# A change to a kernel

A Trainium2 kernel in Tile. Each change is traced through the code before it is run; then its result is given, and at the end why.

## The inputs

From the reference program:

~~~python
D_MODEL = 1024
BATCH = 1
SEQ = 256
DEPTH = 2
HEAD_DIM = 64
NSA_HEADS = 8
NSA_KV_HEADS = 2
NSA_GROUP = NSA_HEADS // NSA_KV_HEADS
RET_HEADS = 8
CMP_BLOCK = 32
CMP_STRIDE = 16
CMP_HIDDEN = 256
SEL_BLOCK = 64
N_SELECT = 16
N_LOCAL_SEL = 2
WINDOW = 512
Q_BLOCK = 128
RET_CHUNK = 128
D_FF = 3584
N_EXPERTS = 8
TOP_K = 2
PLE_DIM = 256
EPS = 1e-6
NEG_INF = -1e30
BIG = 1e9
N_DENSE = (DEPTH + 1) // 2
N_MOE = DEPTH // 2
NSA_Q_COLS = NSA_HEADS * HEAD_DIM
NSA_KV_COLS = NSA_KV_HEADS * HEAD_DIM
NSA_GATE_COLS = 3 * NSA_HEADS
RET_COLS = RET_HEADS * HEAD_DIM
SPLIT_SIZES = (NSA_Q_COLS,) + (NSA_KV_COLS,) * 6 + (NSA_GATE_COLS,) + (RET_COLS,) * 4
IN_COLS = NSA_Q_COLS + 6 * NSA_KV_COLS + NSA_GATE_COLS + 4 * RET_COLS
MIX_WIDTH = NSA_Q_COLS + RET_COLS
kernel_name = "hybrid_nsa_retention_moe_ple"
_drawn_inputs = setup_inputs
def setup_inputs(seed: int = 0) -> dict:
    key = jax.random.key(seed)
    k = jax.random.split(key, 21)
    nrm = lambda kk, shape, scale: jax.random.normal(kk, shape, jnp.float32) * scale
    gain = lambda kk, shape: 1.0 + 0.01 * jax.random.normal(kk, shape, jnp.float32)
    return {
        "x": nrm(k[0], (BATCH, SEQ, D_MODEL), 1.0),
        "p": nrm(k[1], (DEPTH, BATCH, SEQ, PLE_DIM), 1.0),
        "w_in": nrm(k[2], (DEPTH, D_MODEL, IN_COLS), D_MODEL ** -0.5),
        "w_out": nrm(k[3], (DEPTH, MIX_WIDTH, D_MODEL), MIX_WIDTH ** -0.5),
        "g_mix": gain(k[4], (DEPTH, D_MODEL)),
        "g_ffn": gain(k[5], (DEPTH, D_MODEL)),
        "g_ple": gain(k[6], (DEPTH, D_MODEL)),
        "g_final": gain(k[7], (D_MODEL,)),
        "cmp_pos": nrm(k[8], (DEPTH, 2, CMP_BLOCK, HEAD_DIM), 0.1),
        "cmp_w1": nrm(k[9], (DEPTH, 2, CMP_BLOCK, HEAD_DIM, CMP_HIDDEN), (CMP_BLOCK * HEAD_DIM) ** -0.5),
        "cmp_w2": nrm(k[10], (DEPTH, 2, CMP_HIDDEN, HEAD_DIM), CMP_HIDDEN ** -0.5),
        "ret_gn": gain(k[11], (DEPTH, RET_COLS)),
        "ffn_gate": nrm(k[12], (N_DENSE, D_MODEL, D_FF), D_MODEL ** -0.5),
        "ffn_up": nrm(k[13], (N_DENSE, D_MODEL, D_FF), D_MODEL ** -0.5),
        "ffn_down": nrm(k[14], (N_DENSE, D_FF, D_MODEL), D_FF ** -0.5),
        "moe_router": nrm(k[15], (N_MOE, D_MODEL, N_EXPERTS), D_MODEL ** -0.5),
        "moe_gate": nrm(k[16], (N_MOE, N_EXPERTS, D_MODEL, D_FF), D_MODEL ** -0.5),
        "moe_up": nrm(k[17], (N_MOE, N_EXPERTS, D_MODEL, D_FF), D_MODEL ** -0.5),
        "moe_down": nrm(k[18], (N_MOE, N_EXPERTS, D_FF, D_MODEL), D_FF ** -0.5),
        "ple_proj": nrm(k[19], (DEPTH, PLE_DIM, D_MODEL), PLE_DIM ** -0.5),
        "ple_gate": nrm(k[20], (DEPTH, D_MODEL, D_MODEL), D_MODEL ** -0.5),
    }
def setup_inputs(seed=0):
    import zlib
    import numpy as np
    out = dict(_drawn_inputs(seed))
    spreads = {}
    factors = {'g_ple': 200.0, 'g_final': 188.901, 'ret_gn': 10.033, 'g_ffn': 5.103, 'cmp_pos': 3.239}
    for name, (base, spread) in spreads.items():
        noise = np.random.default_rng([zlib.crc32(name.encode()), seed]).standard_normal(out[name].shape)
        drawn = base * np.exp(spread * noise) if base else spread * noise
        out[name] = __import__('jax').numpy.asarray(drawn.astype(out[name].dtype))
    for name, factor in factors.items():
        out[name] = (out[name] * factor).astype(out[name].dtype)
    return out
~~~

## The kernel

This version passes the check below. Parts that the changes do not touch are left out, as marked.

~~~python
from contextlib import ExitStack
import numpy as np
import concourse.bass as bass
import concourse.tile as tile
from concourse import mybir
from concourse._compat import with_exitstack
F32 = mybir.dt.float32
F32R = mybir.dt.float32r
I32 = mybir.dt.int32
AF = mybir.ActivationFunctionType
ALU = mybir.AluOpType
AX = mybir.AxisListType
S, D, FF, NE, PLE = 256, 1024, 3584, 8, 256
DEPTH = 2
KC = D // 128
NT = S // 128
FCH = FF // 512
# ... lines 18 to 24 stand in the diff
    c = {}
    c["ident"] = np.eye(128, dtype=np.float32)
    p = np.arange(128)[:, None]
    k = np.arange(256)[None, :]
    dist = (128 + p - k).astype(np.float64)
# ... lines 30 to 62 left out
    c["tri"] = (np.arange(128)[:, None] < np.arange(128)[None, :]).astype(np.float32)
    c["slots"] = np.broadcast_to(np.arange(128, dtype=np.float32)[None], (128, 128)).copy()
    e = np.arange(8)
    c["tie"] = np.broadcast_to((e[None, :] < e[:, None]).astype(np.float32).reshape(1, 64), (128, 64)).copy()
    names = ("ident", "qscale", "slopes", "cdist", "cmask", "comb", "vmask", "dist", "tri", "slots", "tie")
    small = {n: c.pop(n) for n in names}
    c["pack"] = np.concatenate([small[n] for n in names], axis=1)
    at, o = {}, 0
    for n in names:
        at[n] = (o, o + small[n].shape[1])
# ... lines 73 to 75 left out
def trunk(ctx: ExitStack, tc: tile.TileContext, a, cst, at, out, stop=None):
# ... lines 77 to 79 left out
    base = ctx.enter_context(tc.tile_pool(name="base", bufs=1))
    rawp = ctx.enter_context(tc.tile_pool(name="rawp", bufs=RAWS))
    hip = ctx.enter_context(tc.tile_pool(name="hip", bufs=PARTS))
    lop = ctx.enter_context(tc.tile_pool(name="lop", bufs=PARTS))
    nrm = ctx.enter_context(tc.tile_pool(name="nrm", bufs=1))
    small = ctx.enter_context(tc.tile_pool(name="small", bufs=2))
    psw = ctx.enter_context(tc.tile_pool(name="psw", bufs=4, space=bass.MemoryType.PSUM))
    psa = ctx.enter_context(tc.tile_pool(name="psa", bufs=4, space=bass.MemoryType.PSUM))
    def bank(n=512):
        w = psw.tile([128, 512], F32, name="w")
        return w
# ... lines 91 to 93 left out
    h = base.tile([128, NT, D], F32, name="h")
    pack = base.tile([128, cst["pack"].shape[1]], F32, name="pack")
    K = {n: pack[:, o0:o1] for n, (o0, o1) in at.items()}
    ident = K["ident"]
# ... lines 98 to 103 stand in the diff
        N.gains()
        for n in range(2):
            N.half(0, n)
    def rest_in(N):
        nc.sync.dma_start(h[:, 1], a["x"][0, 128:256, :])
        for n in range(2):
            N.half(1, n)
        nc.sync.dma_start(pack[:, 128:], cst["pack"][:, 128:])
        rows = nrm.tile([128, 128], F32, name="junk")
        nc.vector.memset(rows, 0.0)
        nc.scalar.dma_start(rows[0:8], a["ret_gn"].rearrange("i (c p) -> (i c) p", p=128))
        nc.scalar.dma_start(rows[8:72], a["cmp_pos"].rearrange("i k (j a) d -> (i k j) (a d)", a=2))
        return rows
    def transpose_rows(rows):
# ... lines 118 to 123 stand in the diff
        v = raw[:, :n].rearrange("p (a b) -> p a b", b=shape[1])
        nc.sync.dma_start(v, src)
        return raw, v
    def split(raw, shape, step=1):
        n = shape[0] * shape[1]
        hi = hip.tile([128, 2048], F32R, name="hi")
        lo = lop.tile([128, 2048], F32R, name="lo")
        for j in range(2 // step):
            c = slice(j * step * n // 2, (j + 1) * step * n // 2)
            nc.scalar.copy(hi[:, c], raw[:, c])
            nc.vector.tensor_tensor(lo[:, c], raw[:, c], hi[:, c].bitcast(F32), op=ALU.subtract)
        return tuple(x[:, :n].rearrange("p (a b) -> p a b", b=shape[1]) for x in (hi, lo))
    def weights(src, shape, pool=rawp, step=1):
        raw, _ = load(src, shape, pool)
        return split(raw, shape, step)
    def part(w, kk, cols=slice(None)):
        return pair(w, slice(None), kk, cols)
# ... lines 141 to 148 left out
    def pair(x, *ix):
        return x[0].__getitem__(ix), x[1].__getitem__(ix)
    def rsqrt(v, n):
# ... lines 152 to 155 left out
        nc.vector.tensor_scalar(x, v, EPS, None, op0=ALU.add)
        nc.vector.tensor_scalar(it, x.bitcast(I32), 1, None, op0=ALU.arith_shift_right)
        nc.vector.tensor_scalar(y.bitcast(I32), it, -1.0, float(0x5f3759df), op0=ALU.mult, op1=ALU.add)
        for _ in range(3):
            nc.vector.tensor_tensor(w, y, y, op=ALU.mult)
            nc.vector.scalar_tensor_tensor(w, w, -0.5, x, op0=ALU.mult, op1=ALU.mult)
            nc.vector.scalar_tensor_tensor(y, w, 1.5, y, op0=ALU.add, op1=ALU.mult)
        return y
    class Norm:
        def __init__(self, src):
            self.src = src
            self.g = nrm.tile([128, D], F32, name="gb")
            self.x = None
            self.ss = small.tile([128, NT, 2], F32, name="ss")
# ... lines 170 to 181 stand in the diff
            self.lo = nrm.tile([128, KC, S], F32R, name="xlo")
            return self.hi, self.lo
        def tile(self, t):
            q = slice(t * 128, (t + 1) * 128)
            for b in range(KC // 4):
                p = bank()
                for j in range(4):
                    k = 4 * b + j
                    nc.tensor.transpose(p[:, j * 128:(j + 1) * 128], self.x[:, t, k * 128:(k + 1) * 128], ident)
                pv = p.rearrange("p (k s) -> p k s", k=4)
                ks = slice(4 * b, 4 * b + 4)
                nc.scalar.copy(self.hi[:, ks, q], pv)
                nc.vector.tensor_tensor(self.lo[:, ks, q], pv, self.hi[:, ks, q].bitcast(F32), op=ALU.subtract)
        def factors(self, t, times=()):
            x, y, w, v = (small.tile([128, 1], F32, name="r1_" + c) for c in "xywv")
            it = small.tile([128, 1], I32, name="r1_i")
            ss = self.ss[:, t]
            nc.vector.scalar_tensor_tensor(x, ss[:, 0:1], EPS, ss[:, 1:2], op0=ALU.add, op1=ALU.add)
            nc.vector.tensor_scalar(it, x.bitcast(I32), 1, None, op0=ALU.arith_shift_right)
            nc.vector.tensor_scalar(y.bitcast(I32), it, -1.0, float(0x5f3759df), op0=ALU.mult, op1=ALU.add)
            nc.vector.scalar_tensor_tensor(w, y, y, x, op0=ALU.mult, op1=ALU.mult)
            nc.vector.scalar_tensor_tensor(y, w, -3.0, y, op0=ALU.add, op1=ALU.mult)
            nc.vector.scalar_tensor_tensor(w, y, y, x, op0=ALU.mult, op1=ALU.mult)
            nc.vector.scalar_tensor_tensor(v, w, -40.0 / 3.0, w, op0=ALU.add, op1=ALU.mult)
            nc.vector.scalar_tensor_tensor(y, v, 80.0, y, op0=ALU.add, op1=ALU.mult)
            r = small.tile([128, 1 + len(times)], F32, name=f"r{t}")
            for j, c in enumerate((1.0,) + tuple(times)):
                nc.vector.tensor_scalar(r[:, j:j + 1], y, c * -3.0 / 256.0, None, op0=ALU.mult)
            return [r[:, j:j + 1] for j in range(1 + len(times))]
    def along(rs):
        p = bank()
        for t in range(NT):
            d = small.tile([128, 128], F32, name="diag")
            nc.vector.tensor_scalar(d, ident, rs[t], None, op0=ALU.mult)
            nc.tensor.matmul(p[:, t * 128:(t + 1) * 128], ones, d, start=True, stop=True)
        R = nrm.tile([128, S], F32, name="R")
        nc.vector.tensor_copy(R, p[:, 0:S])
        return R
    def to_pair(pool, src, shape, name, bufs=None):
        hi = pool.tile(shape, F32R, name=name + "h", bufs=bufs)
        lo = pool.tile(shape, F32R, name=name + "l", bufs=bufs)
        nc.scalar.copy(hi, src)
        nc.vector.tensor_tensor(lo, src, hi.bitcast(F32), op=ALU.subtract)
        return hi, lo
    def accumulate(src, nk, lhs, finish, early=None, loaded=()):
        po = [[acc(), acc()] for t in range(NT)]
        nu = nk // 2
        def one(t, n, u, kk, w):
            k = 2 * u + kk
            mm3(po[t][n], lhs(k, t), part(w, kk, slice(n * 512, (n + 1) * 512)),
                start=(k == 0), stop=(k == nk - 1))
        held = []
        for u in range(nu):
            w = split(loaded[u], (2, 1024)) if u < len(loaded) else weights(src(u), (2, 1024))
# ... lines 236 to 253 left out
    def residual(N, rs=None):
        def finish(t, n, p):
            hs = h[:, t, n * 512:(n + 1) * 512]
# ... lines 257 to 262 left out
    def mixer(i, pool, N, after, between, then):
        x = N.begin()
        N.tile(0)
# ... lines 266 to 285 left out
        for t in range(NT):
            o = bank()
            proj(w, [(o, slice(0, 512), t, True)])
            if t == 0:
                between()
                N.tile(1)
# ... lines 292 to 332 left out
        for kv in range(2):
# ... lines 334 to 344 left out
            nc.scalar.copy(b, pu[:, 0:256])
            us.append(b)
        w = cols(1536, 280)
        pv = [acc(), acc()]
        jobs = [(pv[t][:, 0:280], slice(0, 280), t, True) for t in range(NT)]
        proj(w, jobs, (0,))
        pt = bank()
        for kv in range(2):
            for c in range(2):
                o = (kv * 2 + c) * 32
                nc.tensor.matmul(pt[:, o:o + 32], us[kv][:, c * 128:(c + 1) * 128], K["comb"], start=True, stop=True)
# ... lines 356 to 360 left out
        for t in range(NT):
            nc.vector.tensor_scalar(vsw[:, t].rearrange("p b c -> p (b c)"), pv[t][:, 0:256], rs[t], None, op0=ALU.mult)
            nc.scalar.activation(gates[:, t], pv[t][:, 256:280], AF.Exp, scale=f[t][1])
        nc.vector.tensor_scalar(gates, gates, 1.0, None, op0=ALU.add)
        nc.vector.reciprocal(gates, gates)
        gv = gates.rearrange("p t (b g r) -> p t b r g", b=3, g=2)
        pc = bank()
# ... lines 368 to 377 left out
        pvr = bank()
        hr = pool.tile([128, 2, 4, 32], F32, name="hr")
        nc.vector.tensor_copy(hr, hid[:, 1, :, None, :].to_broadcast([128, 2, 4, 32]))
        for c in range(2):
            nc.tensor.matmul(pvr[:, 0:64], hr[:, c].rearrange("p r n -> p (r n)"), w2[:, 1, c, :],
                             start=(c == 0), stop=(c == 1))
# ... lines 384 to 390 stand in the diff
                nc.tensor.matmul(ps[:, t * 128 + c * 32:t * 128 + c * 32 + 32], qT[:, c, t * 128:(t + 1) * 128],
                                 kcz, start=True, stop=True)
        lc = pool.tile([128, NT, 4, 2, 16], F32, name="hr")
        for t in range(NT):
            nc.vector.tensor_tensor(lc[:, t].rearrange("p c g n -> p (c g) n"),
                                    ps[:, t * 128:(t + 1) * 128].rearrange("p (h n) -> p h n", n=16),
                                    K["cdist"][:, None, t * 16:(t + 1) * 16].to_broadcast([128, 8, 16]), op=ALU.add)
        mc = pool.tile([128, 16], F32, name="mc")
        lcv = lc.rearrange("p t c g n -> p (t c g) n")
        nc.vector.tensor_tensor(lcv, lcv, K["slopes"][:, :, None].to_broadcast([128, 16, 16]), op=ALU.mult)
        nc.vector.tensor_reduce(mc, lcv, axis=AX.X, op=ALU.min)
        nc.vector.tensor_tensor(lcv, lcv, mc[:, :, None].to_broadcast([128, 16, 16]), op=ALU.subtract)
        nc.scalar.activation(lcv, lcv, AF.Exp, scale=-1.0)
        cm = K["cmask"].rearrange("p (t n) -> p t n", n=16)
# ... lines 405 to 408 left out
        nc.vector.tensor_reduce(sc, lcv, axis=AX.X, op=ALU.add)
# ... lines 410 to 415 left out
        for t in range(NT):
            nk = 128 * (t + 1)
            po = acc()
            pov = po.rearrange("p (c q) -> p c q", c=4)
            for bi, br in enumerate((2, 1)):
                for g in range(2):
                    P = pool.tile([128, 4, nk], F32, name="P", bufs=3)
                    mn = small.tile([128, 4], F32, name="mn")
                    sm = small.tile([128, 4], F32, name="sm")
                    for c2 in range(2):
# ... lines 426 to 431 left out
                        for j in range(2):
                            c = 2 * c2 + j
                            nc.vector.tensor_tensor_reduce(P[:, c], plv[:, j], K["dist"][:, 256 - nk:256], slope(g, c),
                                                           3e38, ALU.add, ALU.min, mn[:, c:c + 1])
                            nc.scalar.activation(P[:, c], P[:, c], AF.Exp, bias=mn[:, c:c + 1], scale=-1.0,
                                                 accum_out=sm[:, c:c + 1])
                    nc.vector.tensor_scalar(sm, sm, 1e-30, None, op0=ALU.max)
                    nc.vector.reciprocal(sm, sm)
                    nc.vector.tensor_tensor(sm, sm, gv[:, t, br, :, g], op=ALU.mult)
                    for c in range(4):
                        nc.vector.tensor_scalar(P[:, c], P[:, c], sm[:, c:c + 1], None, op0=ALU.mult)
                    for kc in range(t + 1):
                        pp = acc()
                        for c in range(4):
                            nc.tensor.transpose(pp[:, c * 128:(c + 1) * 128], P[:, c, kc * 128:(kc + 1) * 128], ident)
                        pT = pool.tile([128, 512], F32, name="pT", bufs=2)
                        if (g + kc) % 2:
                            nc.vector.tensor_copy(pT, pp)
                        else:
                            nc.scalar.copy(pT, pp)
                        nc.tensor.matmul(po[g * 64:(g + 1) * 64, :], vsw[:, kc, br - 1, g * 64:(g + 1) * 64], pT,
                                         start=(bi == 0 and kc == 0), stop=False, tile_position=(0, 64 * g),
                                         skip_group_check=True)
            if t == 0:
# ... lines 456 to 469 stand in the diff
                    for c in range(4)])
        qrT = pool.tile([128, 4, S], F32, name="qrT")
        for c2 in range(2):
            nc.scalar.copy(qrT[:, 2 * c2:2 * c2 + 2].rearrange("p c s -> p (c s)"), wb[c2])
        wk = cols(2328, 512)
        wb = [bank(), bank()]
        proj_t(wk, [(wb[c // 2][:, (c % 2) * 256:(c % 2 + 1) * 256], slice(c * 128, (c + 1) * 128), c % 2 == 0)
                    for c in range(4)])
        krT = nrm.tile([128, 4, S], F32, name="gb")
        for c2 in range(2):
            nc.scalar.copy(krT[:, 2 * c2:2 * c2 + 2].rearrange("p c s -> p (c s)"), wb[c2])
        wg_ = cols(2840, 512)
        wb = [bank(), bank()]
        jobs = [(wb[t], slice(0, 512), t, True) for t in range(2)]
        proj(wg_, jobs, (0,))
        proj(wg_, jobs, (1,), qk)
        sg = pool.tile([128, NT, 512], F32, name="qT")
        for t in range(NT):
            th = pool.tile([128, 512], F32, name="th")
            nc.scalar.activation(th, wb[t], AF.Tanh, scale=f[t][2])
            nc.vector.scalar_tensor_tensor(sg[:, t], th, 1.0, wb[t], op0=ALU.add, op1=ALU.mult)
        dec = nrm.tile([128, 2048], F32, name="xn")
# ... lines 492 to 513 left out
        for t in range(NT):
            p = acc()
            for hd in range(8):
                c, s = hd // 2, hd % 2
                e = slice(hd * 64, hd * 64 + 64)
# ... lines 519 to 523 left out
            nc.vector.tensor_reduce(mu, pw, axis=AX.X, op=ALU.add)
            nc.vector.tensor_scalar(mu, mu, 1.0 / 64, None, op0=ALU.mult)
            ce = cens[:, t]
            nc.vector.tensor_tensor(ce, pw, mu[:, :, None].to_broadcast([128, 8, 64]), op=ALU.subtract)
            sq = pool.tile([128, 8, 64], F32, name="th")
            nc.scalar.activation(sq, ce, AF.Square, scale=f[t][3])
            nc.vector.tensor_reduce(var[:, t], sq, axis=AX.X, op=ALU.add)
            cen.append(ce)
# ... lines 532 to 538 stand in the diff
        for t in range(NT):
            ce = cen[t]
            ri = rsqrt(var[:, t], 8)
            nc.vector.tensor_scalar(ri, ri, rs[t], f[t][2], op0=ALU.mult, op1=ALU.mult)
            nc.vector.tensor_tensor(ce, ce, ri[:, :, None].to_broadcast([128, 8, 64]), op=ALU.mult)
            cf = ce.rearrange("p h e -> p (h e)")
            nc.vector.tensor_tensor(cf, cf, sg[:, t], op=ALU.mult)
            p = bank()
            for c in range(4):
                nc.tensor.transpose(p[:, c * 128:(c + 1) * 128], cf[:, c * 128:(c + 1) * 128], ident)
            pw = p.rearrange("p (c q) -> p c q", c=4)
            q = slice(t * 128, (t + 1) * 128)
            for c in range(4):
                g = gT[:, 4 * i + c:4 * i + c + 1]
                nc.scalar.activation(mr_[0][:, c, q], pw[:, c], AF.Copy, scale=g)
                nc.vector.scalar_tensor_tensor(mr_[1][:, c, q], pw[:, c], g, mr_[0][:, c, q].bitcast(F32),
                                               op0=ALU.mult, op1=ALU.subtract)
        for _ in prod:
            pass
    def dense(i, pool, keep, N, after):
        x = N.begin()
        N.tile(0)
        N.tile(1)
# ... lines 562 to 564 left out
        wd = a["ffn_down"][f].rearrange("(k p) n -> p k n", p=128)
        def up(m):
            pb = {}
            for nm, src in (("g", wg), ("u", wu)):
                pb[nm] = [bank(), bank()]
                for u in range(2):
                    w = weights(src[:, 4 * u:4 * u + 4, m * 512:(m + 1) * 512], (4, 512))
                    for c in range(4):
                        o = pb[nm][c // 2][:, (c % 2) * 256:(c % 2 + 1) * 256]
                        for kk in range(4):
                            mm3(o, part(w, kk, slice(c * 128, (c + 1) * 128)),
                                pair(x, slice(None), 4 * u + kk), start=(u == 0 and kk == 0 and c % 2 == 0),
# ... lines 577 to 579 left out
            hs = []
            for c2 in range(2):
                sg = pool.tile([128, 512], F32, name="fs", bufs=2)
                nc.vector.tensor_tensor(sg.rearrange("p (c s) -> p c s", c=2), pb["g"][c2].rearrange("p (c s) -> p c s", c=2),
                                        R[0][:, None, :].to_broadcast([128, 2, S]), op=ALU.mult)
                nc.scalar.activation(sg, sg, AF.Silu)
                pr = pool.tile([128, 512], F32, name="fp", bufs=2)
                nc.vector.tensor_tensor(pr, sg, pb["u"][c2], op=ALU.mult)
                hs.append(to_pair(pool, pr, [128, 512], "fh", bufs=4))
            return hs
        H, rs, R = {}, [], []
        def scales():
            rs.extend(N.factors(t)[0] for t in range(NT))
            R.append(along(rs))
        def lhs(k, t):
            o = (k % 2) * 256 + t * 128
            return pair(H[k // 4][(k // 2) % 2], slice(None), slice(o, o + 128))
        down = accumulate(lambda u: wd[:, 2 * u:2 * u + 2, :], 4 * FCH, lhs, residual(after(), rs))
        for m in range(FCH):
            H[m] = up(m)
            if m:
                next(down)
                next(down)
        pp = ple_proj(i, pool, keep)
# ... lines 604 to 618 stand in the diff
            for n in range(2):
                o = bank()
                for kk in range(2):
                    mm3(o, pair(pT, slice(None), slice(kk * 256 + t * 128, kk * 256 + (t + 1) * 128)),
                        part(w, kk, slice(n * 512, (n + 1) * 512)), start=(kk == 0), stop=(kk == 1))
                nc.scalar.activation(pp[:, t, n * 512:(n + 1) * 512], o, AF.Copy, scale=0.5)
        return pp
    def ple(i, pool, N, pp, after, loaded=()):
        x = N.begin()
        N.tile(0)
        nxt = after()
        rs = []
        def second():
            N.tile(1)
            rs.extend(N.factors(t, (0.5,)) for t in range(NT))
        wg = a["ple_gate"][i].rearrange("(k p) n -> p k n", p=128)
        def finish(t, n, p):
            g = pool.tile([128, 512], F32, name="pg", bufs=2)
            nc.scalar.activation(g, p, AF.Tanh, scale=rs[t][1])
            nc.vector.scalar_tensor_tensor(g, g, 1.0, pp[:, t, n * 512:(n + 1) * 512], op0=ALU.add, op1=ALU.mult)
            hs = h[:, t, n * 512:(n + 1) * 512]
            nc.vector.tensor_tensor(hs, hs, g, op=ALU.add)
            nxt.half(t, n)
# ... lines 642 to 648 stand in the diff
        rs = []
# ... lines 650 to 660 stand in the diff
        sel = pool.tile([128, NT, NE], F32R, name="sel")
        lg = pool.tile([128, NT, NE], F32, name="lg")
        lT = rp.tile([NE, S], F32, name="lT")
        tie = K["tie"].rearrange("p (e f) -> p e f", f=NE)
        plt = bank()
        for t in range(NT):
            q = slice(t * 128, (t + 1) * 128)
            xt = []
            for b in range(KC // 4):
                p = bank()
# ... lines 671 to 683 stand in the diff
            rk = rp.tile([128, NE], F32, name="rk", bufs=2)
            mine = lg[:, t, :, None].to_broadcast([128, NE, NE])
            other = lg[:, t, None, :].to_broadcast([128, NE, NE])
            nc.vector.tensor_tensor(c1, other, mine, op=ALU.is_gt)
            nc.vector.tensor_tensor(c2, other, mine, op=ALU.is_equal)
            nc.vector.tensor_tensor(c2, c2, tie, op=ALU.mult)
            nc.vector.tensor_tensor(c1, c1, c2, op=ALU.add)
            nc.vector.tensor_reduce(rk, c1, axis=AX.X, op=ALU.add)
            nc.vector.tensor_scalar(sel[:, t], rk, 1.5, None, op0=ALU.is_lt)
            pp = bank()[:, 0:NE]
            nc.tensor.matmul(pp, tri[:, 0], sel[:, t], start=True, stop=(t == 0))
            if t:
# ... lines 696 to 701 stand in the diff
        def weigh():
            gate = gates[:, :, :, 0]
            mx = pool.tile([128, NT], F32, name="mx")
            nc.vector.tensor_reduce(mx, lg, axis=AX.X, op=ALU.max)
            nc.vector.tensor_tensor(gate, lg, mx[:, :, None].to_broadcast([128, NT, NE]), op=ALU.subtract)
            nc.scalar.activation(gate, gate, AF.Exp)
            nc.vector.tensor_tensor(gate, gate, sel.bitcast(F32), op=ALU.mult)
            nc.vector.tensor_reduce(mx, gate, axis=AX.X, op=ALU.add)
            nc.vector.reciprocal(mx, mx)
            nc.vector.tensor_tensor(gate, gate, mx[:, :, None].to_broadcast([128, NT, NE]), op=ALU.mult)
            for t in range(NT):
                nc.vector.tensor_copy(gates[:, t, :, 1], rs[t].to_broadcast([128, NE]))
            ov = pool.tile([128, NT * NE], F32, name="ov")
            nc.vector.tensor_scalar(ov, pos.rearrange("p t e -> p (t e)"), CAP - 0.5, None, op0=ALU.is_gt)
            ov1 = pool.tile([128, 1], F32, name="ov1")
            nc.vector.tensor_reduce(ov1, ov, axis=AX.X, op=ALU.add)
            pov = bank()
            nc.tensor.matmul(pov[:, 0:1], ones, ov1, start=True, stop=True)
            nc.vector.tensor_copy(ovi, pov[:, 0:1])
        wg, wu = (a[n][f].rearrange("e (k p) n -> e p k n", p=128) for n in ("moe_gate", "moe_up"))
        wd = a["moe_down"][f].rearrange("e (k p) n -> e p k n", p=128)
        def experts(shift, xp, raws, nb):
            def select(e2):
                sm = xp.tile([128, NT, 2, 128], F32R, name="selm")
                for t in range(NT):
                    for j in range(2):
                        e = 2 * e2 + j
                        if shift:
                            nc.vector.tensor_scalar(sm[:, t, j], K["slots"], float(shift), pos[:, t, e:e + 1],
                                                    op0=ALU.add, op1=ALU.is_equal)
                        else:
# ... lines 733 to 746 stand in the diff
                    for t in range(NT):
                        nc.tensor.matmul(p[:, 2 * j:2 * j + 2], sm[:, t, j].bitcast(F32), gates[:, t, 2 * e2 + j],
# ... lines 749 to 754 stand in the diff
                    p = bank()
                    for kk in range(2):
                        k = 2 * k2 + kk
                        for t in range(NT):
                            nc.tensor.matmul(p[:, kk * 256:(kk + 1) * 256], src[:, t, k * 128:(k + 1) * 128],
                                             sm[:, t].rearrange("p j s -> p (j s)"), start=(t == 0), stop=(t == NT - 1))
                    pk = p.rearrange("p (k j s) -> p k j s", k=2, j=2)
                    for j in range(2):
                        dst = xg[j][v][:, 2 * k2:2 * k2 + 2]
                        nc.scalar.copy(dst, pk[:, :, j])
            def column(src, e, m, xg):
                o = bank()
                for u in range(2):
                    w = weights(src[e, :, 4 * u:4 * u + 4, m * 512:(m + 1) * 512], (4, 512), raws, 2)
                    for kk in range(4):
                        k = 4 * u + kk
                        mm3(o, pair(xg[e % 2], slice(None), k), part(w, kk), start=(k == 0), stop=(k == KC - 1))
                return o
            def turn(sg):
# ... lines 774 to 809 stand in the diff
                for k2 in range(KC // 2):
# ... lines 811 to 831 stand in the diff
                    og = column(wg, e, m, G[3])
# ... lines 833 to 852 stand in the diff
            experts(0, xp, rawp, 2)
        def overflow():
            flag = nc.values_load(ovi[0:1, 0:1], min_val=0, max_val=128 * NT * NE)
# ... lines 856 to 861 stand in the diff
            nc.sync.dma_start(out[0, t * 128:(t + 1) * 128, :], h[:, t])
    def row(name, i):
        return a[name][i:i + 1, :]
# ... lines 865 to 870 stand in the diff
            return box[key]
        return make
    for i in range(DEPTH):
        loaded = ()
        with tc.tile_pool(name="mixp", bufs=1) as pool:
            N = box["mix"]
            mixer(i, pool, N, later("ffn", row("g_ffn", i)),
                  (lambda: rows.append(rest_in(N))) if i == 0 else lambda: None,
# ... lines 879 to 881 left out
        with ExitStack() as ctx1:
            def open_pool(name):
                return ctx1.enter_context(tc.tile_pool(name=name, bufs=1))
            if i % 2 == 0:
                keep = open_pool("keep")
# ... lines 887 to 903 stand in the diff
                later("mix", row("g_mix", i + 1) if i + 1 < DEPTH else a["g_final"]), loaded)
        if stop == f"ple{i}":
            return finish()
    N = box["mix"]
    for t in range(NT):
        r = N.factors(t)[0]
        for n in range(2):
            y = N.x[:, t, n * 512:(n + 1) * 512]
            if n:
                nc.vector.tensor_scalar(y, y, r, None, op0=ALU.mult)
            else:
                nc.scalar.activation(y, y, AF.Copy, scale=r)
            nc.sync.dma_start(out[0, t * 128:(t + 1) * 128, n * 512:(n + 1) * 512], y)
def arrays_of(inputs):
# ... lines 918 to 920 left out
    q = q.reshape(DEPTH, D, 2, 4, 64).transpose(0, 1, 3, 2, 4).reshape(DEPTH, D, 512)
    a["w_in"] = np.concatenate((vr, kw, ks, kc, vc, q, vs, vw, gl, qr, kr, gr), axis=2)
    w = a["w_out"].copy()
    w[:, :512] = a["w_out"][:, :512].reshape(DEPTH, 2, 4, 64, D).transpose(0, 2, 1, 3, 4).reshape(DEPTH, 512, D)
    a["w_out"] = w
    return a
def build(nc, a, stop=None):
# ... lines 928 to 932 left out
    cs, at = shape_constants()
    cst = {n: dram("cst_" + n, v) for n, v in cs.items()}
    out = nc.dram_tensor("out_y", (1, S, D), F32, kind="ExternalOutput").ap()
    with tile.TileContext(nc) as tc:
        trunk(tc, args, cst, at, out, stop=stop)
# ... lines 938 to 945 left out
~~~

## The check

Each version is built for the chip and then run in the instruction-level simulator with its race detector on. The run must end, and the outputs must be finite and agree with the reference within bounds. A version can fail by a data race, a semaphore race, a deadlock, NaN or inf, wrong values, a read of memory that it has not written, or a refusal by the build. The simulator fills memory that was never written with NaN and refuses most reads of bytes that still belong to an earlier tile. Tile gives a tile its slot at its first write; tiles of one tag take their slots in the order in which the code first writes them, while other ready work may be reordered; a deadlock over slots is found when the kernel is built.

## Change 1, to the kernel above

~~~diff
--- before.py
+++ after.py
@@ -18,7 +18,7 @@
 CAP = 128
 BIG = 1e30
 EPS = 1e-6
-RAWS, PARTS = 7, 3
+RAWS, PARTS = 8, 3
 def slope(g, r):
     return 2.0 ** -(g * 4 + r + 1)
 def shape_constants():
@@ -98,6 +98,8 @@
     gT = base.tile([128, 128], F32, name="gT")
     ones = base.tile([128, 128], F32, name="ones")
     nc.vector.memset(ones, 1.0)
+    tri = base.tile([128, 2, 128], F32R, name="tri")
+    rt = base.tile([128, KC, NE], F32, name="rt")
     def residual_in(N):
         nc.sync.dma_start(h[:, 0], a["x"][0, 0:128, :])
         nc.scalar.dma_start(ident, cst["pack"][:, 0:128])
@@ -118,6 +120,8 @@
         pg = bank()
         nc.tensor.transpose(pg[:, 0:128], rows, ident)
         nc.scalar.copy(gT, pg[:, 0:128])
+        nc.scalar.copy(tri[:, 0], K["tri"])
+        nc.scalar.copy(tri[:, 1], ones)
     def load(src, shape, pool=rawp):
         n = shape[0] * shape[1]
         raw = pool.tile([128, 2048], F32, name="raw")
@@ -170,12 +174,12 @@
         def gains(self):
             nc.sync.dma_start(self.g, bass.AP(tensor=self.src.tensor, offset=self.src.offset, ap=[[0, 128], [1, D]]))
             return self
-        def half(self, t, n):
+        def half(self, t, n, pool=nrm):
             if self.x is None:
                 self.x = nrm.tile([128, NT, D], F32, name="xn")
             ns = slice(n * 512, (n + 1) * 512)
             nc.vector.tensor_tensor(self.x[:, t, ns], h[:, t, ns], self.g[:, ns], op=ALU.mult)
-            junk = nrm.tile([128, 512], F32, name="junk")
+            junk = pool.tile([128, 512], F32, name="junk")
             nc.scalar.activation(junk, h[:, t, ns], AF.Square, scale=1.0 / 32.0, accum_out=self.ss[:, t, n:n + 1])
         def begin(self):
             self.hi = nrm.tile([128, KC, S], F32R, name="xhi")
@@ -384,7 +388,7 @@
         vb = pool.tile([128, 8, 64], F32, name="th")
         nc.vector.tensor_tensor(vb, pvr[:, None, 0:64].to_broadcast([128, 8, 64]),
                                 K["vmask"][:, :, None].to_broadcast([128, 8, 64]), op=ALU.mult)
-        mn_ = [pool.tile([128, 4, S], F32R, name="mn" + z) for z in "hl"]
+        mns = []
         ps = acc()
         for t in range(NT):
             for c in range(4):
@@ -456,14 +460,15 @@
                 ppt = acc()
                 for t2 in range(NT):
                     nc.tensor.transpose(ppt[:, t2 * 128:(t2 + 1) * 128], lc[:, t2].rearrange("p c g n -> p (c g n)"), ident)
-                pcT = pool.tile([128, NT, 128], F32, name="pcT")
+                pcT = pool.tile([128, NT, 128], F32, name="us0")
                 nc.scalar.copy(pcT.rearrange("p t q -> p (t q)"), ppt[:, 0:256])
             for c in range(4):
                 nc.tensor.matmul(pov[:, c], vb[:, 2 * c:2 * c + 2].rearrange("p g d -> p (g d)"), pcT[:, t],
                                  start=False, stop=(c == 3), skip_group_check=True)
-            q = slice(t * 128, (t + 1) * 128)
-            nc.scalar.copy(mn_[0][:, :, q], pov)
-            nc.vector.tensor_tensor(mn_[1][:, :, q], pov, mn_[0][:, :, q].bitcast(F32), op=ALU.subtract)
+            mn_ = [pool.tile([128, 4, 128], F32R, name=z) for z in (("kz1", "kz2") if t else ("mnh", "mnl"))]
+            nc.scalar.copy(mn_[0], pov)
+            nc.vector.tensor_tensor(mn_[1], pov, mn_[0].bitcast(F32), op=ALU.subtract)
+            mns.append(mn_)
         wq = cols(1816, 512)
         wb = [bank(), bank()]
         proj_t(wq, [(wb[c // 2][:, (c % 2) * 256:(c % 2 + 1) * 256], slice(c * 128, (c + 1) * 128), c % 2 == 0)
@@ -532,7 +537,8 @@
         mr_ = [pool.tile([128, 4, S], F32R, name=z) for z in ("vr", "xs")]
         wo = a["w_out"][i].rearrange("(k p) n -> p k n", p=128)
         prod = accumulate(lambda u: wo[:, 2 * u:2 * u + 2, :], KC,
-                            lambda k, t: pair(mn_ if k < 4 else mr_, slice(None), k % 4, slice(t * 128, (t + 1) * 128)),
+                            lambda k, t: (pair(mns[t], slice(None), k) if k < 4 else
+                                          pair(mr_, slice(None), k - 4, slice(t * 128, (t + 1) * 128))),
                             residual(after()))
         next(prod)
         next(prod)
@@ -604,15 +610,15 @@
         for _ in down:
             pass
         return pp
-    def ple_proj(i, pool, keep):
-        pin = pool.tile([128, NT, PLE], F32, name="pin")
+    def ple_proj(i, pool, keep, name="pT", bufs=1):
+        pin = nrm.tile([128, NT, PLE], F32, name="junk")
         nc.sync.dma_start(pin, a["p"][i, 0].rearrange("(t p) d -> p t d", p=128))
         pb = bank()
         for c in range(2):
             for t in range(NT):
                 nc.tensor.transpose(pb[:, c * 256 + t * 128:c * 256 + (t + 1) * 128],
                                     pin[:, t, c * 128:(c + 1) * 128], ident)
-        pT = to_pair(pool, pb, [128, 512], "pT")
+        pT = to_pair(pool, pb, [128, 512], name, bufs)
         w = weights(a["ple_proj"][i].rearrange("(k p) n -> p k n", p=128), (2, 1024))
         pp = keep.tile([128, NT, D], F32, name="pp")
         for t in range(NT):
@@ -642,7 +648,7 @@
         for _ in accumulate(lambda u: wg[:, 2 * u:2 * u + 2, :], KC,
                             lambda k, t: pair(x, slice(None), k, slice(t * 128, (t + 1) * 128)), finish, second, loaded):
             pass
-    def moe(i, pool, N):
+    def moe(i, pool, N, N2, aside):
         f = i // 2
         xhi = nrm.tile([128, NT, D], F32R, name="xhi")
         xlo = nrm.tile([128, NT, D], F32R, name="xlo")
@@ -650,11 +656,6 @@
         gates = pool.tile([128, NT, NE, 2], F32, name="gate")
         pos = pool.tile([128, NT, NE], F32, name="pos")
         ovi = pool.tile([128, 1], I32, name="ovi")
-        tri = pool.tile([128, 2, 128], F32R, name="tri")
-        nc.scalar.copy(tri[:, 0], K["tri"])
-        nc.scalar.copy(tri[:, 1], ones)
-        rt = pool.tile([128, KC, NE], F32, name="rt")
-        nc.sync.dma_start(rt, a["moe_router"][f].rearrange("(k p) e -> p k e", p=128))
         rtr = ExitStack()
         rp = rtr.enter_context(tc.tile_pool(name="rtr", bufs=1))
         pl = acc()
@@ -671,13 +672,14 @@
                 for j in range(4):
                     k = 4 * b + j
                     nc.tensor.transpose(p[:, j * 128:(j + 1) * 128], N.x[:, t, k * 128:(k + 1) * 128], ident)
-                xt.append(rp.tile([128, 4, 128], F32, name="xft", bufs=2))
+                xt.append(rp.tile([128, 4, 128], F32, name="xft", bufs=4))
                 nc.scalar.copy(xt[b].rearrange("p j s -> p (j s)"), p)
             for k in range(KC):
                 nc.tensor.matmul(pl[0:NE, q], rt[:, k, :], xt[k // 4][:, k % 4], start=(k == 0), stop=(k == KC - 1))
             nc.scalar.copy(lT[:, q], pl[0:NE, q])
             rs.append(N.factors(t)[0])
             nc.tensor.transpose(plt[:, t * NE:(t + 1) * NE], lT[:, q], ident[0:NE, 0:NE])
+        for t in range(NT):
             nc.vector.tensor_scalar(lg[:, t], plt[:, t * NE:(t + 1) * NE], rs[t], None, op0=ALU.mult)
             c1 = rp.tile([128, NE, NE], F32, name="c1", bufs=2)
             c2 = rp.tile([128, NE, NE], F32, name="c2", bufs=2)
@@ -696,6 +698,7 @@
                 nc.tensor.matmul(pp, tri[:, 1], sel[:, 0], start=False, stop=True)
             nc.vector.scalar_tensor_tensor(pos[:, t], pp, 1.0, sel[:, t].bitcast(F32), op0=ALU.add, op1=ALU.mult)
             nc.vector.tensor_scalar(pos[:, t], pos[:, t], -1.0, None, op0=ALU.add)
+        for t in range(NT):
             nc.scalar.copy(xhi[:, t], N.x[:, t])
             nc.vector.tensor_tensor(xlo[:, t], N.x[:, t], xhi[:, t].bitcast(F32), op=ALU.subtract)
         rtr.close()
@@ -733,14 +736,8 @@
                             nc.vector.tensor_scalar(sm[:, t, j], K["slots"], pos[:, t, e:e + 1], None, op0=ALU.is_equal)
                 xg = [[xp.tile([128, KC, 128], F32R, name="xg" + z, bufs=nb + 1) for z in "hl"] for j in range(2)]
                 return [sm, None, None, xg]
-            def slots(e2, G):
+            def factors(e2, G):
                 sm = G[0]
-                G[1] = sT = xp.tile([128, 2, S], F32R, name="selt", bufs=nb)
-                p = bank()
-                for j in range(2):
-                    for t in range(NT):
-                        nc.tensor.transpose(p[:, j * 256 + t * 128:j * 256 + (t + 1) * 128], sm[:, t, j].bitcast(F32), ident)
-                nc.scalar.copy(sT.rearrange("p j s -> p (j s)"), p)
                 G[2] = gs = xp.tile([128, 2, 3], F32, name="gs", bufs=nb)
                 p = bank()
                 for j in range(2):
@@ -749,6 +746,14 @@
                                          start=(t == 0), stop=(t == NT - 1))
                 nc.vector.tensor_copy(gs[:, :, 0:2], p[:, 0:4].rearrange("p (j c) -> p j c", j=2))
                 nc.vector.tensor_tensor(gs[:, :, 2], gs[:, :, 0], gs[:, :, 1], op=ALU.mult)
+            def back(G):
+                sm = G[0]
+                G[1] = sT = xp.tile([128, 2, S], F32R, name="selt")
+                p = bank()
+                for j in range(2):
+                    for t in range(NT):
+                        nc.tensor.transpose(p[:, j * 256 + t * 128:j * 256 + (t + 1) * 128], sm[:, t, j].bitcast(F32), ident)
+                nc.scalar.copy(sT.rearrange("p j s -> p (j s)"), p)
             def gather(G, k2):
                 sm, _, _, xg = G
                 for v, src in enumerate((xhi, xlo)):
@@ -774,36 +779,27 @@
                 p = bank()
                 for c in range(4):
                     nc.tensor.transpose(p[:, c * 128:(c + 1) * 128], sg[:, c * 128:(c + 1) * 128], ident)
-                return to_pair(xp, p, [128, 512], "fh", bufs=2)
-            def down(e, m, hT, pd):
+                return to_pair(xp, p, [128, 512], "fh", bufs=nb)
+            def down(e, m, hT, pd, step=2):
                 for u in range(2):
-                    w = weights(wd[e, :, 4 * m + 2 * u:4 * m + 2 * u + 2, :], (2, 1024), raws, 2)
+                    w = weights(wd[e, :, 4 * m + 2 * u:4 * m + 2 * u + 2, :], (2, 1024), raws, step)
                     for kk in range(2):
                         c = 2 * u + kk
                         for n in range(2):
                             mm3(pd[n], pair(hT, slice(None), slice(c * 128, (c + 1) * 128)),
                                 part(w, kk, slice(n * 512, (n + 1) * 512)),
                                 start=(m == 0 and c == 0), stop=(m == FCH - 1 and c == 3))
-            def leave(e, pd, gs):
-                j = e % 2
-                y = (xp if shift else nrm).tile([128, 2, D], F32R, name="xn")
-                yh, yl = y[:, 0], y[:, 1]
-                for n in range(2):
-                    ns = slice(n * 512, (n + 1) * 512)
-                    nc.scalar.activation(yh[:, ns], pd[n], AF.Copy, scale=gs[:, j, 2:3])
-                    nc.vector.scalar_tensor_tensor(yl[:, ns], pd[n], gs[:, j, 2:3], yh[:, ns].bitcast(F32),
-                                                   op0=ALU.mult, op1=ALU.subtract)
-                return yh, yl
-            def scatter(e, y, sT):
-                for t in range(NT):
-                    for n in range(2):
-                        ns = slice(n * 512, (n + 1) * 512)
-                        p = bank()
-                        st = sT[:, e % 2, t * 128:(t + 1) * 128]
-                        nc.tensor.matmul(p, st, y[0][:, ns], start=True, stop=False)
-                        nc.tensor.matmul(p, st, y[1][:, ns], start=False, stop=True)
-                        hs = h[:, t, ns]
-                        nc.vector.tensor_tensor(hs, p, hs, op=ALU.add)
+            def leave(e, n, pd, gs, y):
+                g = gs[:, e % 2, 2:3]
+                nc.scalar.activation(y[0], pd[n], AF.Copy, scale=g)
+                nc.vector.scalar_tensor_tensor(y[1], pd[n], g, y[0].bitcast(F32), op0=ALU.mult, op1=ALU.subtract)
+            def scatter(e, t, n, y, sT):
+                p = bank()
+                st = sT[:, e % 2, t * 128:(t + 1) * 128]
+                nc.tensor.matmul(p, st, y[0], start=True, stop=False)
+                nc.tensor.matmul(p, st, y[1], start=False, stop=True)
+                hs = h[:, t, n * 512:(n + 1) * 512]
+                nc.vector.tensor_tensor(hs, p, hs, op=ALU.add)
             prev = left = None
             def routed(e2):
                 G = select(e2)
@@ -811,21 +807,36 @@
                     gather(G, k2)
                 if not e2 and not shift:
                     weigh()
-                slots(e2, G)
+                factors(e2, G)
+                if shift:
+                    back(G)
                 return G
-            def finish_prev():
-                e, m, hT, pd, g = prev
-                down(e, m, hT, pd)
-                return (e, leave(e, pd, g[2]), g[1]) if m == FCH - 1 else None
             def drain():
                 e, m, sg, pd, g = prev
-                down(e, m, turn(sg), pd)
-                scatter(e, leave(e, pd, g[2]), g[1])
+                down(e, m, turn(sg), pd, 1)
+                if shift:
+                    for n in range(2):
+                        y = xp.tile([128, 2, 512], F32R, name="y")
+                        y = y[:, 0], y[:, 1]
+                        leave(e, n, pd, g[2], y)
+                        for t in range(NT):
+                            scatter(e, t, n, y, g[1])
+                    return
+                y = [xp.tile([128, 2, 512], F32R, name="xg" + z, bufs=nb + 1) for z in "hl"]
+                y = [(v[:, 0], v[:, 1]) for v in y]
+                for n in range(2):
+                    leave(e, n, pd, g[2], y[n])
+                for t in range(NT):
+                    for n in range(2):
+                        scatter(e, t, n, y[n], g[1])
+                        N2.half(t, n)
             G = nxt = routed(0)
             for e in range(NE):
-                if nb == 1 and e and e % 2 == 0:
+                if shift and e:
                     drain()
-                    prev, nxt = None, routed(e // 2)
+                    prev = None
+                    if e % 2 == 0:
+                        nxt = routed(e // 2)
                 G = nxt if e % 2 == 0 else G
                 pd = [acc(), acc()]
                 for m in range(FCH):
@@ -833,20 +844,35 @@
                     if prev is not None:
                         prev = prev[:2] + (turn(prev[2]),) + prev[3:]
                     if left is not None:
-                        scatter(*left)
+                        pe, y, sT = left
                         left = None
+                        for t in range(NT):
+                            for n in range(2):
+                                scatter(pe, t, n, y[n], sT)
                     ou = column(wu, e, m, G[3])
                     sg = xp.tile([128, 512], F32, name="fs", bufs=nb)
                     nc.scalar.activation(sg, og, AF.Silu, scale=G[2][:, e % 2, 1:2])
                     nc.vector.tensor_tensor(sg, sg, ou, op=ALU.mult)
-                    if nb > 1 and e % 2 and e + 1 < NE:
-                        if m == 1:
-                            nxt = select(e // 2 + 1)
-                            slots(e // 2 + 1, nxt)
-                        elif 2 <= m < 6:
-                            gather(nxt, m - 2)
+                    if not shift:
+                        if m == 2 and e % 2 == 0:
+                            back(G)
+                        if e % 2 and e + 1 < NE:
+                            if m == 1:
+                                nxt = select(e // 2 + 1)
+                                factors(e // 2 + 1, nxt)
+                            elif 2 <= m < 6:
+                                gather(nxt, m - 2)
+                        if e == NE - 1 and m == 2:
+                            aside(xp)
                     if prev is not None:
-                        left = finish_prev()
+                        pe, pm, hT, ppd, g = prev
+                        down(pe, pm, hT, ppd)
+                        if pm == FCH - 1:
+                            y = nrm.tile([128, 2, 2, 512], F32R, name="xn")
+                            y = [(y[:, n, 0], y[:, n, 1]) for n in range(2)]
+                            for n in range(2):
+                                leave(pe, n, ppd, g[2], y[n])
+                            left = (pe, y, g[1])
                     prev = (e, m, sg, pd, G)
             drain()
         with tc.tile_pool(name="exp", bufs=1) as xp:
@@ -856,6 +882,9 @@
             with tc.tile_pool(name="ovf", bufs=1) as xp, tc.tile_pool(name="raw2", bufs=1) as rp:
                 with tc.If(flag > 0):
                     experts(CAP, xp, rp, 1)
+                    for t in range(NT):
+                        for n in range(2):
+                            N2.half(t, n, xp)
         return overflow
     def finish():
         for t in range(NT):
@@ -865,6 +894,7 @@
     box = {"mix": Norm(row("g_mix", 0))}
     residual_in(box["mix"])
     rows = []
+    nc.sync.dma_start(rt, a["moe_router"][0].rearrange("(k p) e -> p k e", p=128))
     def later(key, src):
         def make():
             box[key] = Norm(src).gains()
@@ -887,17 +917,15 @@
                 with tc.tile_pool(name="ffnp", bufs=1) as pool:
                     pp = dense(i, pool, keep, box["ffn"], later("ple", row("g_ple", i)))
             else:
-                overflow = moe(i, open_pool("moep"), box["ffn"])
-                keep = open_pool("keep")
-                with tc.tile_pool(name="projp", bufs=1) as pool:
-                    pp = ple_proj(i, pool, keep)
+                pool = open_pool("moep")
+                kept = []
                 later("ple", row("g_ple", i))()
+                overflow = moe(i, pool, box["ffn"], box["ple"],
+                               lambda xp: kept.append(ple_proj(i, xp, pool, "fh", 2)))
+                pp = kept[0]
                 wg = a["ple_gate"][i].rearrange("(k p) n -> p k n", p=128)
                 loaded = [load(wg[:, 2 * u:2 * u + 2, :], (2, 1024))[0] for u in range(4)]
                 overflow()
-                for t in range(NT):
-                    for n in range(2):
-                        box["ple"].half(t, n)
             if stop == f"ffn{i}":
                 return finish()
             ple(i, open_pool("plep"), box["ple"], pp,
~~~

### Trace

1. Hunks in order.
 - `RAWS` 7→8: one more 8 KiB `raw` slot.
 - `tri`, `rt`: now in `base`, 1024 + 256 bytes.
 - `transpose_rows`: writes `tri`.
 - `half`: takes a pool for `junk`.
 - Mixer: `mn_` becomes per-t tiles, tags `mnh`/`mnl` and `kz1`/`kz2`; `pcT` uses tag `us0`; the `prod` lhs index changes.
 - `ple_proj`: `pin` on `nrm` tag `junk`; `pT` name and bufs are parameters.
 - `moe`: arguments `N2`, `aside`; router loop split in three; `xft` bufs 4.
 - Experts: `slots` split into `factors` and `back`; `selt` bufs 1; `leave`/`scatter` per n and per (t, n); `drain` rewritten; `aside` at e=7, m=2.
 - Overflow: repeats the halves under `tc.If`.
 - Trunk: `rt` DMA at the start; the ple Norm is built before `moe`; `pp` lives in `moep`.

2. `tri` and `rt`. `nc.scalar.copy(tri[:, 0], K["tri"])` reads pack columns loaded by `nc.sync.dma_start(pack[:, 128:], ...)` in `rest_in`, which also returns the `rows` that `transpose_rows(rows)` takes, so the load precedes. `tri[:, 1]` copies `ones`, set by memset. `rt` is loaded from `a["moe_router"][0]`; with DEPTH 2 the only MoE layer is i=1, f=0. Same bytes, written before the matmuls. The line calling `transpose_rows` is left out, but its argument exists only after `rest_in`.

3. Mixer tiles. t=0 writes `mnh`/`mnl` [128,4,128], matching `pov` [128, 4, 128]. The lhs for k=0..3 is `pair(mns[t], slice(None), k)`, a [128,128] block; for k=4..7 it is `mr_` at k-4, equal to the old `k % 4`. Could the t=1 pair overwrite live keys? The definition of `kz1`/`kz2` is left out; branches are br 2 and 1. The t=1 write copies `pov`, which accumulates results of every t=1 score through `P` and `pT`. No later printed line reads window or selected keys, so a slot would be free by then. `pcT` is 1 KiB under `us0`; the printed last reader of `us` is the `pt` matmul, well before t=0's `pcT`. Nothing waits on a later instruction.

4. `ple_proj`. `pin` is 2·256·4 = 2048 bytes, equal to `junk`. In `dense` it is first written before the remaining `for _ in down`, whose finish calls `half`; the transposes read `pin` and need only a `bank()`, so the next `junk` gets its slot. In `moe` the call is at e=7, m=2: `fh` then holds hT for m=1 and gives its second slot to `pT`; hT for m=0 was read by `down` at m=1. At m=3 `turn` takes a slot freed by `down` at m=2 or by the projection. The `fh` cycle closes. PSUM: `og` and `ou` are consumed before `aside`, so `pb` and the `o` banks are free to rotate.

5. Router. First loop: t=0 uses `xft` tiles 1, 2; t=1 tiles 3, 4. `plt` now receives columns 0:8 and 8:16 before either is read. Does the second transpose damage the first? The Trainium skill's PSUM page says a starting write clears only has_written bits in the bank, not data, and VectorE reads data. Intact. `plt` holds one of four `psw` banks throughout; other banks rotate. Second loop at t=1 adds `tri[:, 1]`·`sel[:, 0]`, with `sel[:, 0]` written at t=0. `xhi`/`xlo` are filled in a third loop, before `gather`. `rs` has both entries before the second loop.

6. Selection life. Unshifted: `routed(0)` selects, gathers, weighs, then `factors`; `G[1]` stays None until e=0, m=2 when `back(G)` fills it. First use: `left = (pe, y, g[1])` at e=1, m=0, on the same list object. Middle trip: e2=1 selected at e=1, m=1; `back` at e=2, m=2. The previous `selt` is last read by the e=1 scatter at e=2, m=1, one trip earlier, so one slot suffices. `selm` of e2=1 is read by that `back` before select(2) at e=3, m=1. `gs` has two slots; e2=0's last reader is `leave` at e=2, m=0, and e2=2's is written at e=3. Last: sT of e2=3 is made at e=6, m=2 and used in `drain`.

7. `y` and `xn`. Each y is [128,2,2,512], 8192 bytes: written at (e+1, m=0), read by scatter at (e+1, m=1). The final one, e=6, is released at e=7, m=1; `N2.half` in `drain` then takes the tag. `drain`'s y uses `xgh`/`xgl`: tiles 9 of three slots each, 2·512·4 = 4096 bytes, equal to xg; at most two are held by e2=3, so there is room. Each `N2.half(t, n)` follows the e=7 scatter for that h block; e=6 was scattered at m=1. So `N2.x` reads final h. Its gains `gb` were loaded before `moe`, and the ffn gains have no reader left.

8. Shifted path. At each e>0 `drain()` runs and prev becomes None, so the `pm == FCH - 1` branch and its `nrm` `xn` are never reached; `N2.x` survives. Slots with nb=1: xg 2, fh 1, fs 1; `turn` of the previous sg precedes the next sg, and `down` precedes the next `turn`. `drain` writes one `y` per n and scatters it before the next. `back` in `routed` follows the prior drain. After experts, `N2.half(t, n, xp)` rewrites x and ss; attention's `sm` also takes accum_out into an unseeded tile, so the output replaces rather than adds. If not taken, values from `drain` remain.

9. MoE space in bytes, limit about 208 KiB. Base: 8192 + pack about 3312 (width of `qscale` left out) + 512 + 512 + 1024 + 256 = 13808. Raw 65536; hi and lo 49152. nrm: 2048+4096+8192·3+1024 = 31744. Small, with padding, about 1984. Sum 162224. moep: pp 8192 + about 480 = 8672. exp: xg 24576, selm 2048, selt 2048, gs 64, fs 4096, fh 8192 = 41024. Total 211920, some 900 below. ovf: 16384 + selm 2048 + selt 2048 + 32 + fs 2048 + fh 4096 + y 4096 + junk 2048 = 32800, plus raw2 8192 = 40992: similar. It fits, narrowly, on an estimate for `small` and `qscale`.

10. Mixer space: +8192 +1280, minus 4096 for the smaller `mn` pair and 1024 for `pcT`, net about +4.25 KiB. The mixp total cannot be formed because of left-out tiles. Dense has pp 8, fh 16, fs and fp 8, pT 4 = 36 KiB, well inside.

11. Operands. `scatter` takes sT and y, both F32R; `leave` writes F32R by ScalarE and VectorE from one PSUM input. The `half` inputs are SBUF. `loaded` holds four raws of rawp through the If while the If uses raw2: no slot cycle. `kept[0]` is filled at e=7 before `moe` returns, with `pool` still bound to moep.

12. Weighing. No fault was found. The riskiest new access is `N2.x` taking `xn` in `drain`, closed by the e=6 scatter at e=7, m=1. What remains is the narrow space, with the mixer's total unseen; a build refusal is the main alternative. The forecast is a pass.

Verdict before the run: it passes the check (chance of passing: 83 in 100).

### Result

The version passed the check.

## Why change 1 passed

A near version deadlocked:

~~~text
DeadlockException: Deadlock detected!
Tile selm_16898 (needed by I-16899, InstTensorScalarPtr from kernel.py::733) is waiting for a slot of tag 'selm' (without tag= or offset=, a tile's tag is its name) of pool 'ovf' (bufs=1); all of that tag's slots are held by selm_15059.
Tile xn_14235 (needed by I-14236, InstActivation from kernel.py::794) is waiting for a slot of tag 'xn' (without tag= or offset=, a tile's tag is its name) of pool 'nrm' (bufs=1); all of that tag's slots are held by xn_13165.
[cut]
~~~

From that version to this one:

~~~diff
--- before.py
+++ after.py
@@ -833,7 +833,9 @@
             G = nxt = routed(0)
             for e in range(NE):
-                if shift and e and e % 2 == 0:
+                if shift and e:
                     drain()
-                    prev, nxt = None, routed(e // 2)
+                    prev = None
+                    if e % 2 == 0:
+                        nxt = routed(e // 2)
                 G = nxt if e % 2 == 0 else G
                 pd = [acc(), acc()]
~~~

The easiest place to break is the `xn` slot of `nrm` (bufs=1). This change lets the unshifted `drain` call `N2.half(t, n)`, so `N2.x` takes that slot. It keeps it through `overflow()`, where `N2.half(t, n, xp)` writes it again, and into `ple`, which reads it. Any other `nrm` tile named `xn` written in between must wait for a release that lies later in program order.

The `pm == FCH - 1` branch writes just such a tile. In the passing version `if shift and e:` runs `drain()` at every expert boundary and sets `prev = None`. In the shifted run no earlier expert's last block reaches that branch, and `drain` uses a `y` tile of `xp` instead.

The near version drained only when `e % 2 == 0`. At shifted e=1, m=0 the block e=0, m=6 reached the branch. The message shows `xn_14235`, for an InstActivation, waiting for the slot held by `xn_13165`. Line 794 is the `nc.scalar.activation(y[0], ...)` of `leave`, and the `nrm` tile named `xn` that the code writes just before this one is `N2.x`, so `N2.x` is the holder. `selm_16898` waiting on `selm_15059` is likely the work stuck behind.

The earlier kernel avoided this twice over: its shifted `leave` took `(xp if shift else nrm).tile(...)`, and it called `box["ple"].half(t, n)` only after `overflow()`. The deciding rule is from the language and the message: a slot frees only after its holder's last access.

On a chip. No chip run of this version is shown, and a pass in the simulator leaves that open.

The trace in hindsight. The forecast was right. Step 8 decided it: with `prev` set to None the `nrm` `xn` branch "are never reached" in the shifted run, "`N2.x` survives", which is the point the near version broke. Step 12 ranked the unshifted e=6 hand-over as riskiest, though the shifted run was the closer call.

The byte sums recount: 211920 of about 212,800 in `exp`, 40992 for `ovf` with `raw2`, and a mixer growth of 4352.

Step 9 rested on estimates for `qscale` and `small`, and step 10 on left-out mixer tiles; the pass settles that both fit. Step 3 leaned on left-out definitions of `kz1`, `kz2` and `us0`; the pass raises no conflict there. Whether the overflow branch was taken at run time is not shown.

To carry over. When a change makes a long-lived tile take a single-slot tag earlier, check every later write of that tag up to the tile's last access, including a second call of the same function with other arguments, and find the line that keeps each one unreached.
